# Alternating the order of the high and low weight passes in the tensor engine's turn loop

A Trainium2 kernel in raw Bass, reviewed for correctness before it was run.

## The reference

~~~python
import jax, jax.numpy as jnp
from jax import lax
import numpy as np
D_MODEL = 2048
BATCH = 1
SEQ = 256
DEPTH = 1
CTX_LEN = 256
GRID_W = 64
HEAD_DIM = 128
ATT_W = (3 * D_MODEL) // 4
N_Q_HEADS = ATT_W // HEAD_DIM
N_KV_HEADS = 4
Q_PER_KV = N_Q_HEADS // N_KV_HEADS
KV_W = N_KV_HEADS * HEAD_DIM
FNET_W = D_MODEL // 4
N_FNET_GROUPS = 4
FNET_GROUP = FNET_W // N_FNET_GROUPS
ROPE_THETA = 10000.0
ROPE_AXIS_DIM = HEAD_DIM // 2
ROPE_NFREQ = ROPE_AXIS_DIM // 2
Q_BLOCK = 128
EPS = 1e-6
OFF_Q = 0
OFF_K = OFF_Q + ATT_W
OFF_V = OFF_K + KV_W
OFF_ZA = OFF_V + KV_W
OFF_UB = OFF_ZA + ATT_W
OFF_ZB = OFF_UB + FNET_W
OFF_GA = OFF_ZB + FNET_W
OFF_GB = OFF_GA + D_MODEL
IN_W = OFF_GB + D_MODEL
R_ZA = 0
R_UB = OFF_UB - OFF_ZA
R_ZB = OFF_ZB - OFF_ZA
R_GA = OFF_GA - OFF_ZA
R_GB = OFF_GB - OFF_ZA
def _rmsnorm(x, g):
    xf = x.astype(jnp.float32)
    y = xf * lax.rsqrt(jnp.mean(xf * xf, axis=-1, keepdims=True) + EPS)
    return (y * g.astype(jnp.float32)).astype(x.dtype)
def _modulate(h, shift, scale):
    return h * (1 + scale) + shift
def _heads(p, lo, n_heads):
    b, n, _ = p.shape
    return p[..., lo:lo + n_heads * HEAD_DIM].reshape(b, n, n_heads, HEAD_DIM)
def _axial_rope_tables(n_tokens):
    rows = n_tokens // GRID_W
    row_pos = jnp.repeat(jnp.arange(rows, dtype=jnp.float32), GRID_W)
    col_pos = jnp.tile(jnp.arange(GRID_W, dtype=jnp.float32), rows)
    inv = ROPE_THETA ** (-jnp.arange(ROPE_NFREQ, dtype=jnp.float32) / ROPE_NFREQ)
    ang = jnp.stack([row_pos[:, None] * inv, col_pos[:, None] * inv], axis=1)
    return jnp.cos(ang), jnp.sin(ang)
def _rope(x, cos, sin):
    b, n, h, _ = x.shape
    xf = x.astype(jnp.float32).reshape(b, n, h, 2, 2, ROPE_NFREQ)
    x1, x2 = xf[..., 0, :], xf[..., 1, :]
    cc, ss = cos[None, :, None], sin[None, :, None]
    out = jnp.stack([x1 * cc - x2 * ss, x2 * cc + x1 * ss], axis=-2)
    return out.reshape(b, n, h, HEAD_DIM).astype(x.dtype)
def _attention(q, k, v):
    b, n = q.shape[:2]
    nblk = n // Q_BLOCK
    qb = q.reshape(b, nblk, Q_BLOCK, N_KV_HEADS, Q_PER_KV, HEAD_DIM).transpose(1, 0, 2, 3, 4, 5)
    def block(qi):
        s = jnp.einsum('bqhgd,bkhd->bhgqk', qi, k, preferred_element_type=jnp.float32)
        w = jax.nn.softmax(s, axis=-1).astype(v.dtype)
        return jnp.einsum('bhgqk,bkhd->bqhgd', w, v)
    o = lax.map(block, qb)
    return o.transpose(1, 0, 2, 3, 4, 5).reshape(b, n, ATT_W)
def _fourier_mix(u):
    b, n, _ = u.shape
    ug = u.astype(jnp.float32).reshape(b, n, N_FNET_GROUPS, FNET_GROUP)
    y = jnp.fft.fftn(ug, axes=(1, 3), norm="ortho").real
    return y.reshape(b, n, FNET_W).astype(u.dtype)
def _merge(p_rest, attn, w_pa, w_pb, w_o):
    z_a = p_rest[..., R_ZA:R_UB]
    u_b = p_rest[..., R_UB:R_ZB]
    z_b = p_rest[..., R_ZB:R_GA]
    g_a = jax.nn.sigmoid(p_rest[..., R_GA:R_GB])
    g_b = jax.nn.sigmoid(p_rest[..., R_GB:])
    y_a = (attn * jax.nn.silu(z_a)) @ w_pa
    y_b = (_fourier_mix(u_b) * jax.nn.silu(z_b)) @ w_pb
    return (g_a * y_a + g_b * y_b) @ w_o
def first_inputs(seed: int = 0) -> dict:
    key = jax.random.key(seed)
    ks = jax.random.split(key, 16)
    f32 = jnp.float32
    nrm = lambda k, shape, s: jax.random.normal(k, shape, f32) * s
    return {
        "x": nrm(ks[0], (BATCH, SEQ, D_MODEL), 1.0),
        "c": nrm(ks[1], (BATCH, D_MODEL), 1.0),
        "ctx": nrm(ks[2], (BATCH, CTX_LEN, D_MODEL), 1.0),
        "c_ctx": nrm(ks[3], (D_MODEL,), 1.0),
        "w_ada": nrm(ks[4], (DEPTH, D_MODEL, 3 * D_MODEL), D_MODEL ** -0.5),
        "b_ada": nrm(ks[5], (DEPTH, 3 * D_MODEL), 0.01),
        "norm_g": 1.0 + nrm(ks[6], (DEPTH, D_MODEL), 0.01),
        "w_in": nrm(ks[7], (DEPTH, D_MODEL, IN_W), D_MODEL ** -0.5),
        "q_norm_g": 1.0 + nrm(ks[8], (DEPTH, HEAD_DIM), 0.01),
        "k_norm_g": 1.0 + nrm(ks[9], (DEPTH, HEAD_DIM), 0.01),
        "w_proj_a": nrm(ks[10], (DEPTH, ATT_W, D_MODEL), ATT_W ** -0.5),
        "w_proj_b": nrm(ks[11], (DEPTH, FNET_W, D_MODEL), FNET_W ** -0.5),
        "w_out": nrm(ks[12], (DEPTH, D_MODEL, D_MODEL), D_MODEL ** -0.5),
        "final_g": 1.0 + nrm(ks[13], (D_MODEL,), 0.01),
    }
def first_block(x, c, ctx, c_ctx, w_ada, b_ada, norm_g, w_in, q_norm_g, k_norm_g,
              w_proj_a, w_proj_b, w_out, final_g):
    n_lat = x.shape[1]
    cos, sin = _axial_rope_tables(n_lat)
    q_scale = HEAD_DIM ** -0.5
    silu_c = jax.nn.silu(c)
    silu_cc = jax.nn.silu(c_ctx)
    xs, cs = x, ctx
    for l in range(DEPTH):
        last = l == DEPTH - 1
        w_l = w_in[l]
        shift, scale, gate = jnp.split(silu_c @ w_ada[l] + b_ada[l], 3, axis=-1)
        shift_c, scale_c, gate_c = jnp.split(silu_cc @ w_ada[l] + b_ada[l], 3, axis=-1)
        h = _modulate(_rmsnorm(xs, norm_g[l]), shift[:, None], scale[:, None])
        hc = _modulate(_rmsnorm(cs, norm_g[l]), shift_c, scale_c)
        pc_kv = hc @ w_l[:, OFF_K:OFF_ZA]
        kc = _rmsnorm(_heads(pc_kv, 0, N_KV_HEADS), k_norm_g[l])
        vc = _heads(pc_kv, KV_W, N_KV_HEADS)
        p = h @ w_l
        q = _rope(_rmsnorm(_heads(p, OFF_Q, N_Q_HEADS), q_norm_g[l]), cos, sin) * q_scale
        k = _rope(_rmsnorm(_heads(p, OFF_K, N_KV_HEADS), k_norm_g[l]), cos, sin)
        v = _heads(p, OFF_V, N_KV_HEADS)
        attn = _attention(q, jnp.concatenate([k, kc], axis=1), jnp.concatenate([v, vc], axis=1))
        y = _merge(p[..., OFF_ZA:], attn, w_proj_a[l], w_proj_b[l], w_out[l])
        new_xs = xs + gate[:, None] * y
        if not last:
            qc = _rmsnorm(_heads(hc @ w_l[:, OFF_Q:OFF_K], 0, N_Q_HEADS), q_norm_g[l]) * q_scale
            attn_c = _attention(qc, kc, vc)
            yc = _merge(hc @ w_l[:, OFF_ZA:], attn_c, w_proj_a[l], w_proj_b[l], w_out[l])
            cs = cs + gate_c * yc
        xs = new_xs
    return _rmsnorm(xs, final_g)
SB_HEADS = 16
SB_HEAD_DIM = 128
SB_BLOCK = 128
GDN_HEADS = 16
GDN_K_DIM = 128
GDN_V_DIM = 128
GDN_CONV = 4
GDN_CHUNK = 64
D_FF = -(-8 * D_MODEL // (3 * 256)) * 256
D_SB = SB_HEADS * SB_HEAD_DIM
D_GDN_K = GDN_HEADS * GDN_K_DIM
D_GDN_V = GDN_HEADS * GDN_V_DIM
D_GDN_QKV = 2 * D_GDN_K + D_GDN_V
IN_SPLITS = (D_SB, D_SB, D_SB, D_GDN_QKV, D_GDN_V, GDN_HEADS, GDN_HEADS, D_MODEL, D_MODEL)
IN_OFFSETS = tuple(int(o) for o in np.cumsum(IN_SPLITS)[:-1])
D_IN = int(sum(IN_SPLITS))
def _rms(x, w):
    xf = x.astype(jnp.float32)
    return xf * lax.rsqrt(jnp.mean(xf * xf, axis=-1, keepdims=True) + EPS) * w.astype(jnp.float32)
def _l2norm(x):
    return x * lax.rsqrt(jnp.sum(x * x, axis=-1, keepdims=True) + EPS)
def _heads_2(t, n, d):
    b, s, _ = t.shape
    return t.reshape(b, s, n, d).transpose(0, 2, 1, 3)
def _merge_heads(t):
    b, n, s, d = t.shape
    return t.transpose(0, 2, 1, 3).reshape(b, s, n * d)
def _causal_depthwise_conv(x, w):
    return lax.conv_general_dilated(
        x, w[:, None, :].astype(x.dtype), window_strides=(1,), padding=[(GDN_CONV - 1, 0)],
        dimension_numbers=('NWC', 'WIO', 'NWC'), feature_group_count=x.shape[-1])
def _stick_breaking(q, k, v):
    s_len, d = q.shape[2], q.shape[3]
    scale = d ** -0.5
    outs = []
    for i in range(s_len // SB_BLOCK):
        q0 = i * SB_BLOCK
        kend = q0 + SB_BLOCK
        z = jnp.einsum('bhqd,bhkd->bhqk', q[:, :, q0:kend], k[:, :, :kend]) * scale
        causal = jnp.arange(kend)[None, :] < (q0 + jnp.arange(SB_BLOCK))[:, None]
        log_1m = jnp.where(causal, jax.nn.log_sigmoid(-z), 0.0)
        after = lax.cumsum(log_1m, axis=3, reverse=True) - log_1m
        w = jnp.where(causal, jnp.exp(jax.nn.log_sigmoid(z) + after), 0.0)
        outs.append(jnp.einsum('bhqk,bhkd->bhqd', w, v[:, :, :kend]))
    return jnp.concatenate(outs, axis=2)
def _gated_delta_rule(q, k, v, g, beta):
    b, h, s_len, dk = q.shape
    dv = v.shape[-1]
    n, c = s_len // GDN_CHUNK, GDN_CHUNK
    q = q.reshape(b, h, n, c, dk)
    k = k.reshape(b, h, n, c, dk)
    v = v.reshape(b, h, n, c, dv)
    g = g.reshape(b, h, n, c)
    beta = beta.reshape(b, h, n, c)
    gc = jnp.cumsum(g, axis=-1)
    tril = jnp.tril(jnp.ones((c, c), dtype=bool))
    stril = jnp.tril(jnp.ones((c, c), dtype=bool), k=-1)
    diff = gc[..., :, None] - gc[..., None, :]
    decay = jnp.where(tril, jnp.exp(jnp.where(tril, diff, 0.0)), 0.0)
    kk = jnp.einsum('bhnrd,bhnid->bhnri', k, k)
    m = jnp.eye(c, dtype=q.dtype) + jnp.where(stril, beta[..., :, None] * kk * decay, 0.0)
    solve = lambda rhs: lax.linalg.triangular_solve(m, rhs, left_side=True, lower=True, unit_diagonal=True)
    w_v = solve(beta[..., None] * v)
    w_k = solve((beta * jnp.exp(gc))[..., None] * k)
    attn = jnp.einsum('bhnrd,bhnid->bhnri', q, k) * decay
    q_g = q * jnp.exp(gc)[..., None]
    k_dec = k * jnp.exp(gc[..., -1:] - gc)[..., None]
    g_last = jnp.exp(gc[..., -1])
    def step(state, xs):
        w_v_c, w_k_c, q_g_c, attn_c, k_dec_c, g_last_c = xs
        u = w_v_c - jnp.einsum('bhcd,bhde->bhce', w_k_c, state)
        o = jnp.einsum('bhcd,bhde->bhce', q_g_c, state) + jnp.einsum('bhcj,bhje->bhce', attn_c, u)
        state = g_last_c[..., None, None] * state + jnp.einsum('bhcd,bhce->bhde', k_dec_c, u)
        return state, o
    mv = lambda t: jnp.moveaxis(t, 2, 0)
    state0 = jnp.zeros((b, h, dk, dv), dtype=q.dtype)
    _, o = lax.scan(step, state0, (mv(w_v), mv(w_k), mv(q_g), mv(attn), mv(k_dec), mv(g_last)))
    return jnp.moveaxis(o, 0, 2).reshape(b, h, s_len, dv)
def second_inputs(seed: int = 0) -> dict:
    key = jax.random.key(seed)
    ks = jax.random.split(key, 20)
    f32 = jnp.float32
    nrm = lambda k, shape, s: jax.random.normal(k, shape, f32) * s
    gain = lambda k, shape: 1.0 + 0.02 * jax.random.normal(k, shape, f32)
    dt = jnp.exp(jax.random.uniform(ks[10], (DEPTH, GDN_HEADS), f32, np.log(1e-3), np.log(1e-1)))
    return {
        'x': nrm(ks[0], (BATCH, SEQ, D_MODEL), 1.0),
        'c': nrm(ks[1], (BATCH, D_MODEL), 1.0),
        'w_mod': nrm(ks[2], (DEPTH, D_MODEL, 6 * D_MODEL), 0.5 * D_MODEL ** -0.5),
        'b_mod': nrm(ks[3], (DEPTH, 6 * D_MODEL), 0.02),
        'norm1_w': gain(ks[4], (DEPTH, D_MODEL)),
        'w_in': nrm(ks[5], (DEPTH, D_MODEL, D_IN), D_MODEL ** -0.5),
        'q_norm_w': gain(ks[6], (DEPTH, SB_HEAD_DIM)),
        'k_norm_w': gain(ks[7], (DEPTH, SB_HEAD_DIM)),
        'conv_w': nrm(ks[8], (DEPTH, GDN_CONV, D_GDN_QKV), GDN_CONV ** -0.5),
        'a_log': jnp.log(jax.random.uniform(ks[9], (DEPTH, GDN_HEADS), f32, 1.0, 16.0)),
        'dt_bias': dt + jnp.log(-jnp.expm1(-dt)),
        'o_norm_w': gain(ks[11], (DEPTH, GDN_V_DIM)),
        'p_a': nrm(ks[12], (DEPTH, D_SB, D_MODEL), D_SB ** -0.5),
        'p_b': nrm(ks[13], (DEPTH, D_GDN_V, D_MODEL), D_GDN_V ** -0.5),
        'w_out': nrm(ks[14], (DEPTH, D_MODEL, D_MODEL), D_MODEL ** -0.5),
        'norm2_w': gain(ks[15], (DEPTH, D_MODEL)),
        'w_gate': nrm(ks[16], (DEPTH, D_MODEL, D_FF), D_MODEL ** -0.5),
        'w_up': nrm(ks[17], (DEPTH, D_MODEL, D_FF), D_MODEL ** -0.5),
        'w_down': nrm(ks[18], (DEPTH, D_FF, D_MODEL), D_FF ** -0.5),
    }
def second_block(x, c, w_mod, b_mod, norm1_w, w_in, q_norm_w, k_norm_w, conv_w, a_log, dt_bias,
              o_norm_w, p_a, p_b, w_out, norm2_w, w_gate, w_up, w_down):
    f32 = jnp.float32
    bsz, s_len, _ = x.shape
    h = x.astype(f32)
    c_act = jax.nn.silu(c.astype(f32))
    for l in range(DEPTH):
        mod = c_act @ w_mod[l].astype(f32) + b_mod[l].astype(f32)
        shift1, scale1, gate1, shift2, scale2, gate2 = [t[:, None, :] for t in jnp.split(mod, 6, axis=-1)]
        u = _rms(h, norm1_w[l]) * (1.0 + scale1) + shift1
        proj = u @ w_in[l].astype(f32)
        qa, ka, va, qkv_b, z_b, b_b, a_b, gate_a, gate_b = jnp.split(proj, IN_OFFSETS, axis=-1)
        qa = _rms(_heads_2(qa, SB_HEADS, SB_HEAD_DIM), q_norm_w[l])
        ka = _rms(_heads_2(ka, SB_HEADS, SB_HEAD_DIM), k_norm_w[l])
        va = _heads_2(va, SB_HEADS, SB_HEAD_DIM)
        o_a = _merge_heads(_stick_breaking(qa, ka, va))
        qkv_b = jax.nn.silu(_causal_depthwise_conv(qkv_b, conv_w[l]))
        qb, kb, vb = jnp.split(qkv_b, (D_GDN_K, 2 * D_GDN_K), axis=-1)
        qb = _l2norm(_heads_2(qb, GDN_HEADS, GDN_K_DIM)) * (GDN_K_DIM ** -0.5)
        kb = _l2norm(_heads_2(kb, GDN_HEADS, GDN_K_DIM))
        vb = _heads_2(vb, GDN_HEADS, GDN_V_DIM)
        beta = jax.nn.sigmoid(b_b).transpose(0, 2, 1)
        g = (-jnp.exp(a_log[l].astype(f32)) * jax.nn.softplus(a_b + dt_bias[l].astype(f32))).transpose(0, 2, 1)
        o_b = _gated_delta_rule(qb, kb, vb, g, beta)
        o_b = _rms(o_b, o_norm_w[l]) * jax.nn.silu(_heads_2(z_b, GDN_HEADS, GDN_V_DIM))
        o_b = _merge_heads(o_b)
        merged = (jax.nn.sigmoid(gate_a) * (o_a @ p_a[l].astype(f32))
                  + jax.nn.sigmoid(gate_b) * (o_b @ p_b[l].astype(f32)))
        h = h + gate1 * (merged @ w_out[l].astype(f32))
        u = _rms(h, norm2_w[l]) * (1.0 + scale2) + shift2
        ff = jax.nn.silu(u @ w_gate[l].astype(f32)) * (u @ w_up[l].astype(f32))
        h = h + gate2 * (ff @ w_down[l].astype(f32))
    return h.astype(x.dtype)
def setup_inputs(seed=0):
    out = dict(first_inputs(seed))
    for name, value in second_inputs(seed + 1).items():
        if name != "x":
            out[name + "_2"] = value
    return out
def reference(
    x, c, ctx, c_ctx, w_ada, b_ada, norm_g, w_in, q_norm_g, k_norm_g, w_proj_a, w_proj_b, w_out,
    final_g, c_2, w_mod_2, b_mod_2, norm1_w_2, w_in_2, q_norm_w_2, k_norm_w_2, conv_w_2,
    a_log_2, dt_bias_2, o_norm_w_2, p_a_2, p_b_2, w_out_2, norm2_w_2, w_gate_2, w_up_2,
    w_down_2,
):
    x = first_block(
        x, c, ctx, c_ctx, w_ada, b_ada, norm_g, w_in, q_norm_g, k_norm_g, w_proj_a, w_proj_b,
        w_out, final_g,
    )
    return second_block(
        x, c_2, w_mod_2, b_mod_2, norm1_w_2, w_in_2, q_norm_w_2, k_norm_w_2, conv_w_2, a_log_2,
        dt_bias_2, o_norm_w_2, p_a_2, p_b_2, w_out_2, norm2_w_2, w_gate_2, w_up_2, w_down_2,
    )
_drawn_inputs = setup_inputs
def setup_inputs(seed=0):
    import zlib
    import numpy as np
    out = dict(_drawn_inputs(seed))
    spreads = {}
    factors = {'ctx': 3.473,
     'b_ada': 8.0,
     'norm_g': 8.0,
     'q_norm_g': 8.0,
     'k_norm_g': 8.0,
     'final_g': 5.395,
     'b_mod_2': 2.756,
     'norm1_w_2': 8.0,
     'q_norm_w_2': 26.307,
     'k_norm_w_2': 28.749,
     'o_norm_w_2': 8.0,
     'norm2_w_2': 8.0}
    for name, (base, spread) in spreads.items():
        noise = np.random.default_rng([zlib.crc32(name.encode()), seed]).standard_normal(out[name].shape)
        drawn = base * np.exp(spread * noise) if base else spread * noise
        out[name] = __import__('jax').numpy.asarray(drawn.astype(out[name].dtype))
    for name, factor in factors.items():
        out[name] = (out[name] * factor).astype(out[name].dtype)
    return out
~~~

## The kernel before

This version passed the check below.

Parts that the change does not touch are left out, as marked.

~~~python
import itertools
from collections import Counter
from contextlib import ExitStack
import numpy as np
import concourse.bass as bass
from concourse import mybir
ACT = mybir.ActivationFunctionType
ALU = mybir.AluOpType
AX = mybir.AxisListType
F32 = mybir.dt.float32
F32R = mybir.dt.float32r
BF16 = mybir.dt.bfloat16
I32 = mybir.dt.int32
EPS = 1e-6
QS = 128 ** -0.5
NR, NH, NL = 7, 5, 4
GROUPS = [(0, 1), (1, 1)] + [(k, 2) for k in range(2, 16, 2)]
C_C, C_CC, C_C2, C_BADA, C_NG, C_FG, C_BMOD, C_N1, C_N2 = 0, 16, 32, 48, 96, 112, 128, 224, 240
C_QG, C_KG, C_QN, C_KN, C_ON, C_EPS, C_E2, C_SEL, C_CONV = 256, 257, 258, 259, 260, 261, 262, 264, 272
C_E32 = C_CONV + 192
N_COLS = C_E32 + 32
M_SX, M_AX, M_SC, M_AC, M_GATE, M_MOD, M_A1, M_A2, M_ON, M_FG = 0, 1, 2, 3, 4, 5, 11, 12, 13, 14
K_ID, K_ONE, K_CT, K_ST, K_DFT, K_CS = 0, 128, 256, 512, 768, 1792
# ... lines 24 to 26 left out
SIGNALS = """pe_start pe_gemm pe_kv pe_att pe_four pe_mod pe_norm pe_shift pe_stick pe_ba pe_delta
# ... lines 28 to 32 left out
SHAPES = {"w1": (72, 128, 2048), "w_proj": (16, 128, 2048), "w_out": (16, 128, 2048), "w2": (144, 128, 2048), "w_ba": (128, 512),
# ... lines 34 to 91 left out
class Unit:
    def __init__(self, name, i, bank, rhs, kts, wide=False, late=None):
        self.name, self.i, self.bank, self.rhs, self.kts, self.wide, self.late = name, i, bank, rhs, kts, wide, late
        self.end = None
class Turn:
    def __init__(self, t, weights, tiles, narrow=False):
        self.t, self.weights, self.tiles, self.narrow = t, weights, tiles, narrow
        self.cols = 512 if narrow else 128 * len(tiles)
class Plan:
    def __init__(self, src):
        self.src, self.turns, self.ends, self.units = src, [], {}, {}
        self.mods, self.sums, self.rates = {}, {}, []
        self.build()
    def turn(self, rate, *args, **more):
        self.turns.append(Turn(len(self.turns), *args, **more))
        self.rates.append(rate)
# ... lines 108 to 133 left out
    def build(self):
# ... lines 135 to 163 left out
        self.turn(0, src["w_ba"], [(ba, kt) for kt in range(16)], narrow=True)
        self.finish(ba)
        ring = itertools.cycle((7, 6))
        rate = 0.16
# ... lines 168 to 174 left out
        def gate_a():
            n = next(gates2, None)
            if n is not None:
                single(0.5, "ga2", n, bank(), "u", w2[112 + n], two)
        for g in range(16):
# ... lines 180 to 206 left out
        self.pairs(0.25, [Unit("out2", n, (5, 4)[n], "m2", range(16)) for n in range(2)], lambda i: src["w_out2"][0:2])
        for n in range(2, 16):
            single(0.5 if n < 13 else 0, "out2", n, (5, 4, 7, 6)[n % 4], "m2", src["w_out2"][n], two)
        self.pairs(0, [Unit("wg0", i, (5, 4)[i], "raw2", range(16), late=i) for i in range(2)], lambda i: src["w_gate"][0:2])
        self.pairs(0, [Unit("wu0", 0, 1, "u2", range(16)), Unit("wu0", 1, 2, "u2", range(16)),
                       Unit("wg0", 2, 7, "u2", range(16)), Unit("wg0", 3, 6, "u2", range(16))],
                   lambda i: src["w_up"][0:2] if i == 0 else src["w_gate"][2:4])
        single(0.5, "wu0", 2, 5, "u2", src["w_up"][2], two)
        single(0.5, "wu0", 3, 4, "u2", src["w_up"][3], two)
        ring = itertools.cycle((7, 6))
        for half in range(2):
            for i in range(0 if half else 4, 22):
                single(0.5, f"wg{half}", i, bank(), "u2", src["w_gate"][22 * half + i], two)
                single(0.5, f"wu{half}", i, bank(), "u2", src["w_up"][22 * half + i], two)
            for n in range(16):
                single(0, f"wd{half}", n, bank(), f"ff{half}", src["w_down"][n, :, 2816 * half:2816 * half + 2816], (8, 7, 7))
        e = self.end("out1", 15)
        at = e + 19
        for h in range(16):
            at = max(self.end("gk", h), at)
            self.base("delta", h, at)
            at += 14
        for h in range(16):
            self.base("stick", h, (e + 11, e + 20, e + 29, e + 38)[h] if h < 4 else self.end("sk", h) + 3)
            self.base("turned", h, self.end("sv", h) + (2, 6, 7, 2)[min(h, 3)])
            self.base("key", h, (e + 10, e + 20, e + 25, e + 36)[h] if h < 4 else self.end("sk", h) + 2)
        self.place_mods()
    def place_mods(self):
        src = self.src
        secs = [(M_GATE, 0, C_BADA + 32, src["w_ada"], 0)]
        secs += [(M_MOD + s, 1, C_BMOD + 16 * s, src["w_mod"], 2048 * s) for s in (1, 0, 2, 4, 3, 5)]
        credit, t, gap = 0.0, 0, 0
        for slot, vec, bias, w, at in secs:
            for kt in range(16):
                for half in range(2):
                    while credit < 1 or t < gap:
                        credit += self.rates[t]
                        t += 1
                    credit -= 1
                    c = at + 1024 * half
                    self.mods.setdefault(t - 1, []).append(
                        (slot, vec, kt, half, w[128 * kt:128 * kt + 128, c:c + 1024]))
            at = t - 1
            while any(self.due(at, *x) for x in (("q", 2), ("ub", 2), ("stick",), ("stick", 1), ("stick", 2), ("stick", 3), ("stick", 8))):
                at += 1
            self.sums[at] = (slot, bias)
            self.ends["mod", slot] = at
            gap = at + 3
def block_kernel(nc, src, out):
    es = ExitStack()
    marks = Marks({name: es.enter_context(nc.semaphore(name)) for name in SIGNALS})
    tell, lands, on = marks.tell, marks.lands, marks.on
    plan = Plan({k: np.broadcast_to(np.float32(0), v) for k, v in SHAPES.items()})
    TURNS, due, N = plan.turns, plan.due, len(plan.turns)
    E1, E2, DOWN0, LAST = (plan.end(*x) for x in (("out1", 15), ("out2", 15), ("wd0", 15), ("wd1", 15)))
    base = 16512
    place = lambda name, shape, dtype, at: nc.alloc_sbuf_tensor_at(name, shape, dtype, offset=base + at)
    at = 0
    RAW = [place(f"raw{i}", [128, 1024], F32, at + 4096 * i) for i in range(NR)]
    at += 4096 * NR
    HI = [place(f"whi{i}", [128, 1024], F32R, at + 4096 * i) for i in range(NH)]
    at += 4096 * NH
    LO = [place(f"wlo{i}", [128, 1024], F32R, at + 4096 * i) for i in range(NL)]
    at += 4096 * NL
    a_h = at
    HL = place("act", [128, 2, 2, 16, 256], F32R, at)
    H, L = HL[:, 0, :, :, :], HL[:, 1, :, :, :]
    XS = place("xs", [128, 16, 256], F32, a_h + 16384)
    at += 65536
    a_c = at
    XC = place("xc", [128, 16, 512], F32, a_c)
    KT = place("k_t", [128, 4, 512], F32, a_c)
    V = place("v_tok", [128, 4, 512], F32, a_c + 8192)
    PB = [place(f"prob{i}", [128, 2, 512], F32, a_c + 16384 + 4096 * i) for i in range(2)]
    PTB = [place(f"prob_t{i}", [128, 4, 256], F32, a_c + 24576 + 4096 * i) for i in range(2)]
    KS = [place(f"k_swap{i}", [128, 256], F32, a_c + 24576 + 1024 * i) for i in range(2)]
    MHL = place("m_act", [128, 2, 16, 256], F32R, a_c)
    MH, ML = MHL[:, 0, :, :], MHL[:, 1, :, :]
    MA = place("merge_a", [128, 16, 256], F32, a_c)
    OB = place("out_b", [128, 16, 256], F32, a_c + 16384)
    HR = place("h_res", [128, 16, 256], F32, a_c + 16384)
    FHL = place("ff_act", [128, 2, 6, 256], F32R, a_c)
    FH, FL = FHL[:, 0, :, :], FHL[:, 1, :, :]
    c1 = lambda name, i, n=256, dtype=F32: place(name, [128, n], dtype, a_c + 1024 * i)
    SBX, SBS, SBY, SBW, SBK, SBT = (c1(f"sb_{x}", i) for i, x in enumerate("xsywkt"))
    SBV = [c1(f"sb_v{i}", 6 + i) for i in range(2)]
    SBZ, SBL, SBA = (c1(f"sb_{x}", 8 + 2 * i, 384) for i, x in enumerate("zla"))
    SBAR, SBH = c1("sb_ar", 12, 384, F32R), c1("sb_h", 14, 384, F32R)
    at += 32768
    ACC = place("acc", [128, 2048], F32, at)
    CW = place("c_wide", [128, 16, 32], F32, at)
# ... lines 298 to 300 left out
    KB = place("kb", [128, 256], BF16, at + 1024 + 4 * (N_K2 - 256))
    at += 8192
    COLS = place("cols", [128, N_COLS], F32, at)
    at += 4 * N_COLS
    MOD = place("mod", [128, 16, 16], F32, at)
    CA = place("c_act", [128, 2, 16], F32, at + 1024 + 256)
    ONER = place("one_r", [128, 128], F32R, at + 1024 + 384)
    TRIR = place("tri_r", [128, 128], F32R, at + 1024 + 896)
    at += 1024 + 1408
    BETA = place("beta", [128, 2, 16], F32, at)
    G = place("g", [128, 2, 16], F32, at + 128)
    GB = place("g_bias", [128, 3, 16], F32, at + 256)
    EA = place("ea", [128, 16], F32, at + 448)
    DTB = place("dtb", [128, 16], F32, at + 512)
    at += 576
    SM = [place(f"small{i}", [128, 8], F32, at + 32 * i) for i in range(16)]
    at += 1024
    SH = place("shift", [128, 16, 2], F32R, at)
# ... lines 319 to 321 left out
    NROW, NV, NY, NW = (t(f"norm_{x}", 2 * i, 512) for i, x in enumerate("rvyw"))
    ROWS = [t(f"rows{i}", 8 + 2 * i, 512) for i in range(2)]
    U0 = [t(f"u0_{i}", 12 + i) for i in range(4)]
    U1 = [t(f"u1_{i}", 16 + i) for i in range(4)]
    BIG = t("big", 20)
    KSQ = [t(f"k_sq{i}", 2 * i, 512) for i in range(2)]
    KG = [t(f"k_g{i}", 4 + 2 * i, 512) for i in range(2)]
    KY, KW = t("k_y", 8, 512), t("k_w", 10, 512)
    VT = [t(f"v_t{i}", k, 512) for i, k in enumerate((12, 14, 23))]
    QG = [t(f"q_g{i}", 16 + i) for i in range(2)]
    QSQ = t("q_sq", 18)
    QSW = t("q_sw", 19)
    ZX = [t(f"z_x{i}", 20 + i) for i in range(2)]
    ZW = t("z_w", 22)
    FA, UB = t("f_a", 0, 512), t("u_b", 2)
    GA = [t(f"g_a{i}", 4 + i) for i in range(2)]
    GG = [t(f"g_b{i}", 6 + i) for i in range(2)]
    PX = [t(f"p_x{i}", 8 + i) for i in range(2)]
    PY = [t(f"p_y{i}", 10 + i) for i in range(2)]
    OSQ = [t(f"o_sq{i}", 12 + 2 * i, 512) for i in range(2)]
    OSUM, RV, RY, RW = (t(f"o_{x}", 16 + 2 * i, 512) for i, x in enumerate(("sum", "rv", "ry", "rw")))
    OPU = [t(f"op_u{i}", i) for i in range(4)]
    KQ = t("kq", 0, 512)
    SA = [t(f"s_a{i}", 2 + 2 * i, 512) for i in range(2)]
    DT = t("d_t", 6, 384)
    LT = t("l_t", 7.5, 128)
    SB = [t(f"s_b{i}", 8 + i) for i in range(2)]
    IX = [t(f"i_x{i}", 10 + i) for i in range(2)]
    IT = [t(f"i_t{i}", 12 + i) for i in range(2)]
    CY, CTH, GSQ, GCB, VV, UU = (t(x, 14 + i) for i, x in enumerate(("c_y", "c_th", "g_sq", "g_cb", "v_v", "u_u")))
    ZG = [t(f"z_g{i}", 20 + i) for i in range(2)]
    ZGW = t("z_gw", 22)
    XP = t("x_p", 23, 260)
    PM = t("p_m", 24.25, 128)
    KEEP = t("keep", 24.75)
# ... lines 357 to 359 left out
    BSQ = [t(f"b_sq{i}", 10 + i) for i in range(2)]
    BSUM, BY, BV, BW = (t(f"b_{x}", 12 + i) for i, x in enumerate(("sum", "y", "v", "w")))
    BPU = [t(f"b_pu{i}", 16 + i) for i in range(4)]
    WG = [t(f"w_g{i}", i) for i in range(6)]
    WU = [t(f"w_u{i}", 6 + i) for i in range(2)]
    WT = t("w_t", 8)
    DO = [t(f"d_o{i}", 20 + i) for i in range(4)]
    PS = [es.enter_context(nc.psum_tensor(f"ps{i}", [128, 512], F32)) for i in range(8)]
# ... lines 368 to 380 left out
    X = {"x1": lambda kt: HL[:, :, 0, kt, :], "u": lambda kt: HL[:, :, 0, kt, :], "raw": lambda kt: HL[:, :, 0, kt, :], "m2": lambda kt: HL[:, :, 0, kt, :],
# ... lines 382 to 384 left out
    S = [(j, i) for j, (k, n) in enumerate(GROUPS) for i in range(4 if n == 1 else 8)]
    s_at = {x: i for i, x in enumerate(S)}
    s_tiles = _s_tiles()
    KV = _kv_tiles()
    kv_at = lambda j, part=0: j if j < 2 else 2 + 2 * (j - 2) + part
    LOADS = []
# ... lines 391 to 420 left out
    def sp(e):
        e.dma_start(COLS[:, :], src["cols"]).then_inc(*lands("cols_in", "cols"))
        e.dma_start(K1[:, 0:256], src["k1"][:, 0:256]).then_inc(*lands("k1_in", "k1"))
        for i, kts in enumerate((slice(0, 2), slice(2, 6), slice(6, 10), slice(10, 14), slice(14, 16))):
            e.dma_start(XC[:, kts, :], src["xc"][:, kts, :]).then_inc(*lands(f"xc_in{i}", "xc", i))
        for r, (source, cols, label) in enumerate(LOADS):
            if r >= NR:
# ... lines 428 to 435 left out
    def pe(e):
# ... lines 437 to 442 left out
        def flip(o, i):
            return e.transpose(o, i, ident)
        def scale_rows(j, tiles):
            b = PS[6 if j == 1 else 7]
            c = 128 * GROUPS[j][1]
# ... lines 448 to 465 left out
        def kv(j, part, count, first=0):
            i = kv_at(j, part)
            u0, m, k0, n = KV[i]
            hi, lo = HI[i % NH], LO[i % NL]
            e.wait_ge(*on("hi", i))
            for kt in range(k0, k0 + n):
                e.wait_ge(*on("x1", kt))
            for x in range(first, first + count):
                u = u0 + x
                o = both(PS[u][:, :])
                if j == 0 and u == 5:
                    e.wait_ge(*on("norm_rows"))
                if j == 0 and u == 6:
                    e.wait_ge(*on("cols_taken", 1))
                for k in range(n):
                    kt = k0 + k
                    at = 128 * (n * x + k)
                    mm(o, hi[:, at:at + 128], L[:, :, kt, :], kt == 0, False)
                    mm(o, hi[:, at:at + 128], H[:, :, kt, :], False, False)
                if x == first:
                    e.wait_ge(*on("lo", i))
                for k in range(n):
                    kt = k0 + k
                    at = 128 * (n * x + k)
                    p = mm(o, lo[:, at:at + 128], H[:, :, kt, :], False, kt == 15)
                if x == m - 1:
                    p.then_inc(*tell("pe_gemm", "w_done", i))
                elif j == 8:
                    p.then_inc(*tell("pe_kv", "kv_done", u))
        e.wait_ge(*on("k1"))
# ... lines 496 to 503 left out
        mm(PS[6][:, :], ones, NROW[:, :], True, True).then_inc(*tell("pe_start", "norm_sum"))
        scale_rows(0, [1, 2, 3])
        e.wait_ge(*on("norm_v"))
        pick(0)
        scale_rows(1, [0, 1])
        scale_rows(1, [2, 3])
        kv(0, 0, 3)
        pick(1)
        kv(0, 0, 4, 3)
        scale_rows(2, range(4))
        kv(1, 0, 4)
        scale_rows(2, range(4, 8))
        kv(1, 0, 1, 4)
        pick(2)
        kv(1, 0, 2, 5)
        for j in range(3, 9):
            scale_rows(j, range(4))
            kv(j - 1, 0, 3)
            scale_rows(j, range(4, 8))
            kv(j - 1, 1, 1)
            pick(j)
            kv(j - 1, 1, 3, 1)
        kv(8, 0, 3)
        kv(8, 1, 4)
        held[7] = [("cols_taken", 8)]
        held[0], held[1], held[2], held[3] = ([("kv_k", i)] for i in range(4))
        held[4], held[5], held[6] = ([("kv_v", i)] for i in range(3))
        for turn in TURNS:
            t, n = turn.t, 16 + turn.t
            hi, lo = HI[n % NH], LO[n % NL]
            e.wait_ge(*on("hi", n))
            for j, (u, kt) in enumerate(turn.tiles):
                if turn.narrow:
                    break
                if kt == u.kts[0]:
                    claim(u.bank)
                b, w = PS[u.bank], hi[:, 128 * j:128 * j + 128]
                e.wait_ge(*on(u.rhs, kt)) if not u.wide else None
                if u.wide:
                    mm(both(b[:, :]), w, L[:, :, kt, :], kt == u.kts[0], False)
                    mm(both(b[:, :]), w, H[:, :, kt, :], False, False)
                else:
                    mm(both(b[:, :]), w, X[u.rhs](kt), kt == u.kts[0], False)
            for kvi in range(4):
                if t == 2 * kvi + 1:
                    b = 2 if kvi == 3 else 0
                    claim(b)
                    e.wait_ge(*on("kv_sq", kvi))
                    mm(PS[b][:, :], ones, KSQ[kvi % 2][:, :], True, True).then_inc(*tell("pe_kv", "kv_sum", kvi))
                    held[b] = [("kv_var", kvi)]
            for k, kvi in enumerate((2, 0, 3, 1)):
                if t == 2 + 2 * k:
                    claim(4)
                    e.wait_ge(*on("kv_v", kvi))
                    vt = VT[k % 3]
                    for x in range(4):
                        p = flip(PS[4][:, 128 * x:128 * x + 128], vt[:, 128 * x:128 * x + 128])
                    p.then_inc(*tell("pe_kv", "kv_flip", kvi))
                    held[4] = [("v", kvi)]
            for h in due(t, "q", 2):
                claim(5)
                e.wait_ge(*on("q_sq", h))
                mm(PS[5][:, 0:1], QSQ[:, 0:128], one, True, True)
                mm(PS[5][:, 1:2], QSQ[:, 128:256], one, True, True).then_inc(*tell("pe_att", "q_sum", h))
                held[5] = [("q_var", h)]
            for h in due(t, "q", 5):
                e.wait_ge(*on("q_rope", h))
                e.wait_ge(*on("k_t", h // 3))
                for i in range(2):
                    claim(i)
# ... lines 574 to 605 left out
            for g in due(t, "ub", 5):
                claim(4)
                e.wait_ge(*on("f_a", g))
                for i in range(2):
                    for x in range(2):
                        c = K_DFT + 512 * i + 256 * x
                        p = mm(PS[4][:, 0:256], FA[:, 256 * i + 128 * x:256 * i + 128 * x + 128], K1[:, c:c + 256],
                               i == 0 and x == 0, i == 1 and x == 1)
                p.then_inc(*tell("pe_four", "f_out", g))
                held[4] = [("w_full", 12 + g)]
# ... lines 616 to 691 left out
            for _ in due(t, "ba"):
                claim(1)
                e.wait_ge(*on("lo", n))
                o = PS[1][0:32, 0:256]
                for kt in range(16):
# ... lines 697 to 700 left out
                    p = mm(o, lo[:, w], H[:, 0, kt, :], False, kt == 15)
                p.then_inc(*tell("pe_gemm", "w_done", n))
            for _ in due(t, "ba", 2):
                claim(0)
# ... lines 705 to 739 left out
            for h in due(t, "delta", 5):
# ... lines 741 to 745 left out
                mm(PS[c][:, :], KQ[:, 0:128], KQ[:, :], True, True)
                mm(both(PS[c + 1][:, 0:256]), KQ[:, 128:256], both(KQ[:, :])[:, :, 128:256], True, True)
                mm(PS[c + 1][:, 256:257], GSQ[:, 0:128], one, True, True)
                mm(PS[c + 1][:, 257:258], GSQ[:, 128:256], one, True, True).then_inc(*tell("pe_delta", "g_prod", h))
# ... lines 750 to 775 left out
                e.wait_ge(*on("g_u", h, 0))
                mm(PS[c + 1][:, 0:128], SA[h % 2][:, 128:256], UU[:, 0:128], True, True).then_inc(*tell("pe_delta", "g_next", h))
                held[c + 1] = [("g_rest", h)]
            for h in due(t, "delta", 26):
                c = 2 * (h % 2)
                claim(c)
                e.wait_ge(*on("g_rest", h))
                e.wait_ge(*on("g_tx", h))
                mm(PS[c][:, 0:128], IT[h % 2][:, 0:128], VV[:, 128:256], True, True).then_inc(*tell("pe_delta", "g_u1", h))
                held[c] = [("g_u", h, 1)]
            for h in due(t, "delta", 27):
                c = 2 * (h % 2)
                claim(c + 1)
                e.wait_ge(*on("g_u", h, 1))
                mm(PS[c + 1][:, 0:128], SA[h % 2][:, 256:384], UU[:, 0:128], True, True)
                mm(PS[c + 1][:, 128:256], SA[h % 2][:, 384:512], UU[:, 0:128], True, False)
                mm(PS[c + 1][:, 128:256], SB[h % 2][:, 128:256], UU[:, 128:256], False, True).then_inc(*tell("pe_delta", "g_o", h))
                held[c + 1] = [("g_scaled", h)]
            for h in due(t, "delta", 31):
                c = 2 * (h % 2)
                claim(c)
                e.wait_ge(*on("g_scaled", h))
                flip(PS[c][:, 0:128], UU[:, 0:128])
                flip(PS[c][:, 128:256], UU[:, 128:256]).then_inc(*tell("pe_delta", "g_out", h))
                held[c] = [("g_ob", h)]
            if turn.narrow:
                continue
            e.wait_ge(*on("lo", n))
            for j, (u, kt) in enumerate(turn.tiles):
                b, w = PS[u.bank], slice(128 * j, 128 * j + 128)
                if u.late is not None:
                    name = "u" if u.rhs == "raw" else "u2"
                    if kt == 0 and u.late == 0:
                        claim(3)
                        e.wait_ge(*on("shift", name))
                    o = PS[3][:, 2 * u.late:2 * u.late + 2]
                    mm(o, hi[:, w], SH[:, kt, :], kt == 0 and u.late == 0, False)
                    p = mm(o, lo[:, w], SH[:, kt, :], False, kt == 15 and u.late == 1)
                    if kt == 15 and u.late == 1:
                        p.then_inc(*tell("pe_shift", "shift_sum", name))
                        held[3] = [("offset", name)]
                if u.wide:
                    p = mm(both(b[:, :]), lo[:, w], H[:, :, kt, :], False, kt == u.kts[-1])
                else:
                    p = mm(b[:, 256:512], lo[:, w], X[u.rhs](kt)[:, 0, :], False, kt == u.kts[-1])
                if kt == u.kts[-1]:
                    held[u.bank] = [("taken", u.name, u.i) if not u.wide else ("kv_v", u.i)]
            p.then_inc(*tell("pe_gemm", "w_done", n))
    def kv_end(u):
        return on("w_done", kv_at(8, u // 3)) if u in (2, 6) else on("kv_done", u)
    def act(e):
        table = [None]
        def run(o, i, func, **more):
            if func == ACT.Tanh:
                table[0] = "tanh"
            return e.activation(o, i, func, **more)
        def copy(o, i, scale=1.0):
            return e.activation(o, i, ACT.Copy, scale=scale)
        def ln_table():
            if table[0] != "ln":
                table[0] = "ln"
                e.preload_act_table_set("natural_log_exp_and_others")
        def hi(n, r, cols):
            e.wait_ge(*landed(r))
            if n >= NH:
                e.wait_ge(*on("w_done", n - NH))
            copy(HI[n % NH][:, 0:cols], raw(r)[:, 0:cols]).then_inc(*tell("act_hi", "hi", n))
        def hi_turn(t):
            if t < N:
                hi(16 + t, w_raw[t], TURNS[t].cols)
        def hi_kv(j, part=0):
            i = kv_at(j, part)
            hi(i, kv_raw[i], 128 * KV[i][1] * KV[i][3])
        def taken(name, i, o, *busy):
            u = plan.units[name, i]
            e.wait_ge(*on("w_done", 16 + u.end))
            for label in busy:
                e.wait_ge(*on(*label))
            copy(o[:, 0:256], PS[u.bank][:, 0:256]).then_inc(*tell("act_join", "half", name, i))
# ... lines 855 to 861 left out
        e.wait_ge(*on("cols"))
        for i, c in enumerate((C_C, C_CC, C_C2)):
            run(BIG[:, 16 * i:16 * i + 16], col(c, 16), ACT.Tanh, scale=0.5).then_inc(*tell("act_start", "c_tanh", i))
        e.wait_ge(*on("k1"))
# ... lines 866 to 920 left out
        for t in range(N + 4):
# ... lines 922 to 949 left out
            for x, name in enumerate(("gq", "gk", "gv")):
                for h in due(t, name, 1):
                    e.wait_ge(*on("conv", *conv_before(x, h)))
                    u = plan.units[name, h]
                    e.wait_ge(*on("w_done", 16 + u.end))
                    copy(XP[:, 4:260], PS[u.bank][:, 0:256]).then_inc(*tell("act_join", "half", name, h))
            for h in due(t, "gz", 1):
# ... lines 957 to 983 left out
            for n in due(t, "out2", 1):
# ... lines 985 to 989 left out
                run(sq[:, :], x, ACT.Square).then_inc(*tell("act_out", "b_sq", n))
                e.wait_ge(*on("scale", "u2"))
                copy(H[:, 1, n, :], x, scale=MOD[:, M_A2, n:n + 1]).then_inc(*tell("act_out", "raw2_hi", n))
            for h in due(t, "delta", 9):
# ... lines 994 to 1082 left out
            for at_, k, kvi in ((0, 0, 2), (1, 1, 0), (2, 2, 3), (4, 3, 1)):
                if t == at_:
                    if kvi == 3:
                        e.wait_ge(*on("w_done", 16 + 1))
                    else:
                        e.wait_ge(*kv_end(4 + kvi))
# ... lines 1089 to 1123 left out
            for h in due(t, "q", 9):
                e.wait_ge(*on("w_full", h))
                if h == 0:
                    e.wait_ge(*on("w_done", 16 + 1))
                copy(H[:, 1, h, :], ZX[h % 2][:, :]).then_inc(*tell("act_att", "w_hi", h))
            for g in due(t, "ub", 6):
# ... lines 1130 to 1140 left out
            for i, (last, kts) in enumerate((("pa", slice(0, 2)), ("pa", slice(2, 12)), ("pb", slice(12, 16)))):
                if t == plan.end(last, 15) + 1:
                    e.wait_ge(*on("w_done", 16 + t - 1))
                    v = src["xc"].rearrange("p k (s t) -> p k s t", s=2)
                    e.dma_start(XS[:, kts, :], v[:, kts, 0, :]).then_inc(*lands(f"xs_in{i}", "xs", i))
            if t == E1:
                ln_table()
# ... lines 1148 to 1159 left out
            for name, end, o, place_, slot in (("u", E1, H[:, 0, :, :], OPU, M_MOD), ("u2", E2, H[:, 1, :, :], BPU, M_MOD + 3)):
                for kt in operands_at(t - end):
                    e.wait_ge(*on("w_done", 16 + end + 1 + kt // 4))
                    e.wait_ge(*on("op_full", name, kt))
                    run(o[:, kt, :], place_[kt % 4][:, :], ACT.Identity, bias=MOD[:, slot, kt:kt + 1]).then_inc(
# ... lines 1165 to 1172 left out
            for slot, name in ((M_MOD, "u"), (M_MOD + 3, "u2")):
                if t == plan.ends["mod", slot] + 1:
                    e.wait_ge(*on("mod", slot))
                    if name == "u2":
                        e.wait_ge(*on("shift_sum", "u"))
                    copy(SH[:, :, 0], MOD[:, slot, :]).then_inc(*tell("act_bound", "shift_hi", name))
            if t == E1 + 3:
                e.wait_ge(*on("f_out", 3))
# ... lines 1181 to 1192 left out
            for h in due(t, "sq", 1):
                e.wait_ge(*(on("taken", "sq", h) if h else on("fixed", "u", 0)))
                run(SBS[:, :], SBX[:, :], ACT.Square).then_inc(*tell("act_stick", "sb_sq", h)) if h else None
            for h in due(t, "sk", 1):
                if h:
# ... lines 1198 to 1226 left out
            for _ in due(t, "ba", 1):
                e.wait_ge(*on("w_done", 16 + t - 1))
                copy(UU[0:32, :], PS[1][0:32, 0:256]).then_inc(*tell("act_ba", "ba_row"))
            for _ in due(t, "ba", 2):
# ... lines 1231 to 1281 left out
            for h in ob_at(t):
                e.wait_ge(*on("g_ob", h))
                e.wait_ge(*on("w_done", 16 + plan.end("pa2", 15)))
                copy(H[:, 1, h, :], OB[:, h, :]).then_inc(*tell("act_merge", "ob_hi", h))
            for n in due(t, "gb2", 1):
                e.wait_ge(*on("taken", "gb2", n))
                run(GB2[n % 8][:, :], GB2[n % 8][:, :], ACT.Tanh, scale=0.5).then_inc(*tell("act_merge", "gb2", n))
            for n in m2_at(t):
                e.wait_ge(*on("mb", n))
                e.wait_ge(*on("w_done", 16 + plan.end("gb2", 15)))
                copy(H[:, 0, n, :], MA[:, n, :], 0.5).then_inc(*tell("act_merge", "m2_hi", n))
            if t == plan.end("pa2", 15) + 12:
                e.wait_ge(*on("ob", 15))
                e.dma_start(HR[:, :, :], spill).then_inc(*lands("h_in", "h"))
            for half in range(2):
# ... lines 1297 to 1301 left out
                for i in due(t, f"wu{half}", 2):
                    k = 22 * half + i
                    e.wait_ge(*on("ff_full", k))
                    if half:
                        e.wait_ge(*on("w_done", 16 + DOWN0))
                    o = H[:, 0, i, :] if i < 16 else FH[:, i - 16, :]
                    copy(o, WG[k % 6][:, :], 0.5).then_inc(*tell("act_ff", "ff_hi", half, i))
            for k in range(2):
                if t == E2 + 10 + k:
                    e.wait_ge(*on("fixed", "u2", k))
                    wg_tanh(e, run, k)
            for n in due(t, "wd1", 1):
# ... lines 1314 to 1341 left out
    def dve(e):
        def tt(o, a, b, op):
            return e.tensor_tensor(o, a, b, op)
        def ts(o, a, s, op, s2=None, op2=None):
            return e.tensor_scalar(o, a, s, None, op) if op2 is None else e.tensor_scalar(o, a, s, s2, op, op2)
        def stt(o, a, s, b, op, op2, **more):
            return e.scalar_tensor_tensor(o, a, s, b, op, op2, **more)
        def lo(n, r, cols):
            e.wait_ge(*on("hi", n))
            if n >= NL:
                e.wait_ge(*on("w_done", n - NL))
            h = HI[n % NH][:, 0:cols]
            tt(LO[n % NL][:, 0:cols], raw(r)[:, 0:cols], h.bitcast(F32), ALU.subtract).then_inc(*tell("dve_lo", "lo", n))
        def lo_kv(j, part=0):
            i = kv_at(j, part)
# ... lines 1357 to 1452 left out
        for t in range(N + 4):
# ... lines 1454 to 1476 left out
            for name, res, slot in (("out1", XS, M_GATE), ("out2", HR, M_MOD + 2), ("wd0", HR, M_MOD + 5), ("wd1", HR, M_MOD + 5)):
                for n in due(t, name, 1):
                    u = plan.units[name, n]
                    x, g, b = res[:, n, :], MOD[:, slot, n:n + 1], PS[u.bank]
                    e.wait_ge(*on("w_done", 16 + u.end))
                    e.wait_ge(*on("mod", slot))
                    if name == "out1":
# ... lines 1484 to 1494 left out
            for slot in mod_due(t - 1):
# ... lines 1496 to 1515 left out
                if slot == M_MOD + 4:
                    e.wait_ge(*on("mod", slot))
                    stt(MOD[:, M_A2, :], o, 1.0, col(C_N2, 16), ALU.add, ALU.mult).then_inc(*tell("dve_mod", "scale", "u2"))
                if slot in (M_MOD, M_MOD + 3):
                    name = "u" if slot == M_MOD else "u2"
                    e.wait_ge(*on("shift_hi", name))
                    tt(SH[:, :, 1], o, SH[:, :, 0].bitcast(F32), ALU.subtract).then_inc(*tell("dve_mod", "shift", name))
            for h in due(t, "q", 3):
                qg = QG[h % 2]
# ... lines 1525 to 1679 left out
            for name, end, units in (("u", E1, (("sq", 0), ("sk", 0))), ("u2", E2, (("wg0", 0), ("wg0", 1)))):
                if t == end + 5:
                    sm = SM[8]
                    e.wait_ge(*on("shift_sum", name))
                    e.tensor_copy(sm[:, 0:4], PS[3][:, 0:4]).then_inc(*tell("dve_bound", "offset", name))
                    e.wait_ge(*on("offset", name))
                    tt(sm[:, 4:6], sm[:, 0:4:2], sm[:, 1:4:2], ALU.add).then_inc(*tell("dve_bound", "offset_sum", name))
                    e.wait_ge(*on("root", name))
# ... lines 1688 to 1748 left out
            for h in due(t, "delta", 5):
# ... lines 1750 to 1762 left out
                tt(both(SA[h % 2][:, :]), both(ba[:, :]), two(DT[:, 0:256]), ALU.mult)
                tt(both(SB[h % 2][:, :]), both(b2[:, 0:256]), two(DT[:, 256:384]), ALU.mult).then_inc(*tell("dve_delta", "g_sb", h))
            for h in due(t, "delta", 25):
                e.wait_ge(*on("g_next", h))
# ... lines 1767 to 1853 left out
    def inverse_start(e, tt, stt, h):
# ... lines 1855 to 1858 left out
        if h > 1:
            e.wait_ge(*on("g_u1", h - 2))
        tt(both(tm[:, :]), two(LT[:, :]), both(k2(K_M1, 256)), ALU.mult).then_inc(*tell("dve_delta", "g_m1", h))
        e.wait_ge(*on("g_m1", h))
        tt(both(tm[:, :]), two(ident), both(tm[:, :]), ALU.subtract).then_inc(*tell("dve_delta", "g_m2", h))
        e.wait_ge(*on("g_m2", h))
        e.transpose(x[:, :], tm[:, :]).then_inc(*tell("dve_delta", "g_x", h, 0))
# ... lines 1866 to 1874 left out
    def pool(e):
# ... lines 1876 to 1888 left out
        for t in range(N + 4):
            for h in due(t, "q", 2):
                sm = SM[h % 3]
                e.wait_ge(*on("q_var", h))
                rsqrt(sm[:, 2:4], sm[:, 0:2], sm[:, 4:6], "pool_att", ("q", h))
                e.tensor_scalar(sm[:, 2:4], sm[:, 2:4], QS, None, ALU.mult).then_inc(*tell("pool_att", "q_root", h))
            if t == E1 + 12:
                e.wait_ge(*on("u", 15))
                e.memset(XP[:, 0:4], 0.0).then_inc(*tell("pool_zero", "conv", "pad"))
            for h in due(t, "key"):
                sm = SM[9 + h % 2]
                e.wait_ge(*on("sb_kvar", h))
                rsqrt(sm[:, 2:4], sm[:, 0:2], sm[:, 4:6], "pool_stick", ("sk", h))
                e.tensor_scalar(sm[:, 2:4], sm[:, 2:4], QS, None, ALU.mult).then_inc(*tell("pool_stick", "sb_rk", h))
            for h in due(t, "delta", 5):
                s1, s2 = SM[4 + h % 2], SM[6 + h % 2]
# ... lines 1905 to 1911 left out
                e.wait_ge(*on("g_beta", h))
                e.tensor_scalar(c1, c1, 0.25, None, ALU.mult).then_inc(*tell("pool_delta", "g_c1", h))
                e.wait_ge(*on("g_c1", h))
                e.tensor_tensor(c2, c1, rk, ALU.mult).then_inc(*tell("pool_delta", "g_c2", h))
                e.wait_ge(*on("g_ik", h))
                e.tensor_scalar(fq, rq, 0.5 * QS, None, ALU.mult).then_inc(*tell("pool_delta", "g_coef", h))
            for h in due(t, "delta", 27):
                s1, s2 = SM[4 + h % 2], SM[6 + h % 2]
# ... lines 1920 to 1954 left out
def _constants():
# ... lines 1956 to 1960 left out
    pos = np.stack([np.repeat(np.arange(4.0), 64), np.tile(np.arange(64.0), 4)])
# ... lines 1962 to 1983 left out
def _lay_out(x):
# ... lines 1985 to 2030 left out
    cols[:, C_E32:C_E32 + 32] = np.tile(np.eye(32), (4, 1))
# ... lines 2032 to 2035 left out
def kernel(**inputs):
# ... lines 2037 to 2041 left out
    src = {k: nc.dram_tensor("in_" + k, v.shape, F32, kind="ExternalInput").ap() for k, v in arrays.items()}
    src["spill"] = nc.dram_tensor("spill", (128, 16, 256), F32).ap()
    src["scratch"] = nc.dram_tensor("scratch", (16, 256), F32).ap()
    out = nc.dram_tensor("out_0_dram", (2048, 256), F32, kind="ExternalOutput").ap()
# ... lines 2046 to 2049 left out
~~~

## The change

Each turn multiplies the rounded weight (`HI`) and its remainder (`LO`) by the activations in two passes, with the attention, stick and delta work between them. The change moves the passes into helpers `high` and `low`. In `Plan.build` it marks every second eligible turn `low_first`, so that the low passes of neighbouring turns lie side by side. Turns that open an accumulation, that are wide, late or narrow, or that belong to the phases named in `busy`, keep the old order.

~~~diff
--- before.py
+++ after.py
@@ -230,8 +230,14 @@
             self.base("stick", h, (e + 11, e + 20, e + 29, e + 38)[h] if h < 4 else self.end("sk", h) + 3)
             self.base("turned", h, self.end("sv", h) + (2, 6, 7, 2)[min(h, 3)])
             self.base("key", h, (e + 10, e + 20, e + 25, e + 36)[h] if h < 4 else self.end("sk", h) + 2)
         self.place_mods()
+        busy = (*(x + y for x in "sg" for y in "qkvz"), "q", "za", "v", "ba")
+        low = False
+        for turn in self.turns:
+            begins = turn.narrow or any(u.name in busy or u.wide or u.late is not None or kt == u.kts[0] for u, kt in turn.tiles)
+            turn.low_first = low and not begins
+            low = not turn.narrow and not turn.low_first
     def place_mods(self):
         src = self.src
         secs = [(M_GATE, 0, C_BADA + 32, src["w_ada"], 0)]
         secs += [(M_MOD + s, 1, C_BMOD + 16 * s, src["w_mod"], 2048 * s) for s in (1, 0, 2, 4, 3, 5)]
@@ -527,24 +533,54 @@
         kv(8, 1, 4)
         held[7] = [("cols_taken", 8)]
         held[0], held[1], held[2], held[3] = ([("kv_k", i)] for i in range(4))
         held[4], held[5], held[6] = ([("kv_v", i)] for i in range(3))
+        def high(turn, last):
+            n = 16 + turn.t
+            hi, p = HI[n % NH], None
+            e.wait_ge(*on("hi", n))
+            for j, (u, kt) in enumerate(turn.tiles):
+                if kt == u.kts[0]:
+                    claim(u.bank)
+                b, w = PS[u.bank], hi[:, 128 * j:128 * j + 128]
+                if u.wide:
+                    mm(both(b[:, :]), w, L[:, :, kt, :], kt == u.kts[0], False)
+                    p = mm(both(b[:, :]), w, H[:, :, kt, :], False, False)
+                else:
+                    e.wait_ge(*on(u.rhs, kt))
+                    p = mm(both(b[:, :]), w, X[u.rhs](kt), kt == u.kts[0], last and kt == u.kts[-1])
+            return p
+        def low(turn, last):
+            n = 16 + turn.t
+            hi, lo, p = HI[n % NH], LO[n % NL], None
+            e.wait_ge(*on("lo", n))
+            for j, (u, kt) in enumerate(turn.tiles):
+                b, w = PS[u.bank], slice(128 * j, 128 * j + 128)
+                if u.late is not None:
+                    name = "u" if u.rhs == "raw" else "u2"
+                    if kt == 0 and u.late == 0:
+                        claim(3)
+                        e.wait_ge(*on("shift", name))
+                    o = PS[3][:, 2 * u.late:2 * u.late + 2]
+                    mm(o, hi[:, w], SH[:, kt, :], kt == 0 and u.late == 0, False)
+                    p = mm(o, lo[:, w], SH[:, kt, :], False, kt == 15 and u.late == 1)
+                    if kt == 15 and u.late == 1:
+                        p.then_inc(*tell("pe_shift", "shift_sum", name))
+                        held[3] = [("offset", name)]
+                if u.wide:
+                    p = mm(both(b[:, :]), lo[:, w], H[:, :, kt, :], False, last and kt == u.kts[-1])
+                else:
+                    p = mm(b[:, 256:512], lo[:, w], X[u.rhs](kt)[:, 0, :], False, last and kt == u.kts[-1])
+            return p
         for turn in TURNS:
             t, n = turn.t, 16 + turn.t
             hi, lo = HI[n % NH], LO[n % NL]
-            e.wait_ge(*on("hi", n))
-            for j, (u, kt) in enumerate(turn.tiles):
-                if turn.narrow:
-                    break
-                if kt == u.kts[0]:
-                    claim(u.bank)
-                b, w = PS[u.bank], hi[:, 128 * j:128 * j + 128]
-                e.wait_ge(*on(u.rhs, kt)) if not u.wide else None
-                if u.wide:
-                    mm(both(b[:, :]), w, L[:, :, kt, :], kt == u.kts[0], False)
-                    mm(both(b[:, :]), w, H[:, :, kt, :], False, False)
-                else:
-                    mm(both(b[:, :]), w, X[u.rhs](kt), kt == u.kts[0], False)
+            if turn.narrow:
+                e.wait_ge(*on("hi", n))
+            elif turn.low_first:
+                low(turn, False)
+            else:
+                high(turn, False)
             for kvi in range(4):
                 if t == 2 * kvi + 1:
                     b = 2 if kvi == 3 else 0
                     claim(b)
@@ -799,29 +835,13 @@
                 flip(PS[c][:, 128:256], UU[:, 128:256]).then_inc(*tell("pe_delta", "g_out", h))
                 held[c] = [("g_ob", h)]
             if turn.narrow:
                 continue
-            e.wait_ge(*on("lo", n))
-            for j, (u, kt) in enumerate(turn.tiles):
-                b, w = PS[u.bank], slice(128 * j, 128 * j + 128)
-                if u.late is not None:
-                    name = "u" if u.rhs == "raw" else "u2"
-                    if kt == 0 and u.late == 0:
-                        claim(3)
-                        e.wait_ge(*on("shift", name))
-                    o = PS[3][:, 2 * u.late:2 * u.late + 2]
-                    mm(o, hi[:, w], SH[:, kt, :], kt == 0 and u.late == 0, False)
-                    p = mm(o, lo[:, w], SH[:, kt, :], False, kt == 15 and u.late == 1)
-                    if kt == 15 and u.late == 1:
-                        p.then_inc(*tell("pe_shift", "shift_sum", name))
-                        held[3] = [("offset", name)]
-                if u.wide:
-                    p = mm(both(b[:, :]), lo[:, w], H[:, :, kt, :], False, kt == u.kts[-1])
-                else:
-                    p = mm(b[:, 256:512], lo[:, w], X[u.rhs](kt)[:, 0, :], False, kt == u.kts[-1])
+            p = high(turn, True) if turn.low_first else low(turn, True)
+            p.then_inc(*tell("pe_gemm", "w_done", n))
+            for u, kt in turn.tiles:
                 if kt == u.kts[-1]:
                     held[u.bank] = [("taken", u.name, u.i) if not u.wide else ("kv_v", u.i)]
-            p.then_inc(*tell("pe_gemm", "w_done", n))
     def kv_end(u):
         return on("w_done", kv_at(8, u // 3)) if u in (2, 6) else on("kv_done", u)
     def act(e):
         table = [None]
~~~

## The check

The check is the build for the chip, then a run in the instruction-level simulator with its race detector on. The run must end, and the outputs must be finite and agree with the reference within bounds. The ways it can end:

A. it passes
B. a data race: two accesses to the same memory (SBUF, PSUM or DRAM) that nothing orders, a PSUM bank conflict among them
C. a semaphore race: a wait that different increments can meet, or an increment or clear that is not ordered with a wait and can change what the wait sees
D. deadlock or hang: instructions wait on each other for ever, whether the build finds the cycle, the simulator stops, or the run times out
E. NaN or inf turns up in an output or on the way
F. wrong values: finite, but they differ from the reference by more than the check allows
G. a read of memory that was never written or still holds another tile's data, or an access out of bounds
H. the build refuses the kernel: no space, an operand or instruction that the hardware rules do not allow, or a check of the builder such as low-precision accumulation
I. the chip stops the program with an error

## The review, before the run

**Operands of the reordered pass (most doubtful).** Before the change, every non-wide tile went through `e.wait_ge(*on(u.rhs, kt))` in the high pass. The low pass ran later on the same engine and needed no operand wait of its own. `high` keeps that wait.

In a `low_first` turn `low` waits only on `on("lo", n)`, which covers the weight remainder. It then reads `X[u.rhs](kt)[:, 0, :]`, the H half of the activation. In a `low_first` turn that read now comes before the turn's operand waits. It is safe only if some earlier wait already covers those `kt`.

- `ga`, `gb`, `ub` and other x1 units: `kv` already waited for every `x1` index. Safe.
- Later `wg`/`wu` singles: every `u2` index was waited for by earlier units. Safe.
- `wd0`, `wd1`: the split is (8, 7, 7), and only the middle turn (`kt` 8–14) goes low-first. Those `ff` tiles are many turns old, and the fresh ones (15–21) go high-first. Probably safe.
- `out2` 0 and 1: with 1024 weight columns, a paired turn appears to hold two units of four `kt`. The turns then cover `kt` 0–3 (begins, high), 4–7 (low), 8–11 (high) and 12–15 (low). The last one reads `m2` 12–15 with no wait. ACT writes them with `copy(H[:, 0, n, :], MA[:, n, :], 0.5)` after `mb`, only shortly before.
- `wu0` 0/1 interleaved with `wg0` 2/3 on `u2`: E2+5 and E2+6 begin. If the two pairs alternate, E2+7, E2+9 and E2+11 are low-first on `kt` 4–7, 8–11 and 12–15. These are the first uses of those tiles. ACT writes them as `run(o[:, kt, :], place_[kt % 4][:, :], ACT.Identity, ...)` into `H[:, 1, :, :]`, over the `raw2` values. The writes wait on the raw reads and on `op_full`, which appears to need the norm's root, so they come turn by turn in this same window. `u` and `u2` share `operands_at`, and the pool waits for `u` 15 only at E1+12.

**Could `lo` order it by transitivity?** DVE's `lo(n)` waits for `hi(n)` and `w_done` of `n - NL`, with NL = 4. The weights are split ahead of use, likely up to three turns. DVE at about E2+4 would then make the remainder for E2+7, before it has waited for the `u2` tiles 4–7. Nothing in `lo` names an activation. The loop lines that place `lo` are hidden, so this is a route by which the order could survive.

The old bytes there are finite `raw2` or `u` values. The fault would therefore show as an unordered ACT write against a PE read, before any comparison of outputs.

**PSUM flags.** `begins` excludes any turn with `kt == u.kts[0]`, so outside the narrow turn the start flag on a unit's own bank is always in a high pass over all 512 columns. The PSUM page of the Trainium skill says later matmuls without that flag accumulate where the bits are set. A low pass into `b[:, 256:512]` therefore adds. The stop flag is set only in the turn's second pass, through `last`. Safe.

**Bank claims.** `claim(u.bank)` stays at the first tile, and `held` is set after the last pass. Late units are excluded from `low_first`, so the claim of bank 3 and `shift_sum` are unchanged. Safe.

**Counts.** There is one `w_done` per non-narrow turn, on the last matmul of the second pass. The narrow `ba` turn keeps its own increment and still waits on `hi`. Safe.

**Weight buffers.** `HI` and `LO` are refilled after `w_done` of `n - 5` and `n - 4`, which now follows both passes in either order. Safe.

**Deadlock.** A low-first turn needs `lo(n)` before its middle work. That would hang only if DVE made `lo(n)` after waiting on that same middle work. Splitting at least one turn ahead rules this out, and the `busy` phases keep the old order.

**Numerics and shapes.** The same products go to the same columns, and only the order of the fp32 sums changes. Safe.

Least trust: `low`, when called as `low(turn, False)` on the first `u2` and `m2` consumers.

A 0.13, B 0.77, C 0.01, D 0.04, E 0.01, F 0.02, G 0.01, H 0.01, I 0.00

Forecast: B

## The result

The version read memory that it had not written, or went out of bounds.

~~~text
RuntimeError: Attempt to read data for sbuf tensor m_act_76 (id: 33) accessed memory that's potentially conflicting with
  - v_tok_69 (line 269, 
~~~

## The repair

A later version passed the same check. Against the failing version:

~~~diff
--- before.py
+++ after.py
@@ -563,18 +563,19 @@
                     o = PS[3][:, 2 * u.late:2 * u.late + 2]
                     mm(o, hi[:, w], SH[:, kt, :], kt == 0 and u.late == 0, False)
                     p = mm(o, lo[:, w], SH[:, kt, :], False, kt == 15 and u.late == 1)
                     if kt == 15 and u.late == 1:
                         p.then_inc(*tell("pe_shift", "shift_sum", name))
                         held[3] = [("offset", name)]
                 if u.wide:
                     p = mm(both(b[:, :]), lo[:, w], H[:, :, kt, :], False, last and kt == u.kts[-1])
                 else:
+                    e.wait_ge(*on(u.rhs, kt))
                     p = mm(b[:, 256:512], lo[:, w], X[u.rhs](kt)[:, 0, :], False, last and kt == u.kts[-1])
             return p
         for turn in TURNS:
             t, n = turn.t, 16 + turn.t
             hi, lo = HI[n % NH], LO[n % NL]
             if turn.narrow:
                 e.wait_ge(*on("hi", n))
             elif turn.low_first:
                 low(turn, False)
~~~

## Why

**The fault.** Before the change, the high pass ran first in every turn that was not narrow. For a non-wide tile it issued `e.wait_ge(*on(u.rhs, kt))` before its matmul. The low pass came later on the same engine and relied on that wait.

The change makes some turns run `low(turn, False)` first. `low` waits on `on("lo", n)`, which covers the weight remainder. It then goes straight to `p = mm(b[:, 256:512], lo[:, w], X[u.rhs](kt)[:, 0, :], ...)`. The operand wait stayed in `high`, which in such a turn comes only after the middle work. Unless some earlier wait, the one on `lo` included, already covers that `kt`, the tensor engine reads an operand whose production nothing orders before it.

**How the message comes about.** The refused read is of `m_act`. That is `MHL`, shape `[128, 2, 16, 256]` in F32R, placed at `a_c`.

- One `kt` of one half takes 256 × 4 = 1024 bytes per partition, so `MH` spans bytes 0 to 16383 from `a_c`.
- `V` (`v_tok`) is `[128, 4, 512]` in F32 at `a_c + 8192`, so it spans bytes 8192 to 16383.
- The overlap in the `MH` half is exactly `kt` 8 to 15. `KT` lies under `kt` 0 to 7.

The low pass takes index 0 of the operand, which for an operand in `MHL` would be `MH`. So the read falls within `kt` 8 to 15, on bytes that still hold the token values of attention, and the simulator refuses bytes that belong to another tensor. The refusal comes before those bytes are rewritten through `m_act`, and before any comparison of outputs.

The `begins` rule fits this range. The turn that opens a unit stays high-first, so only a later turn of the unit can be low-first. A 2048-column weight row holds sixteen 128-column tiles. If `two` splits it 8 and 8, the second turn of a single unit is `kt` 8 to 15. In paired units it would be a later group of four.

**The repair.** It adds one line in the non-wide branch of `low`: `e.wait_ge(*on(u.rhs, kt))`. `high` uses the same signal before it reads both halves of the operand, so it also covers the half that `low` reads. This cures the fault: the read now follows its producer, and the checker is not bypassed. In a high-first turn the line is redundant. In a low-first turn the wait in `high` becomes the redundant one.

The repair does not touch the `last` flags, the `begins` rule, the single `w_done` increment, the moved `held` update or the `late` branch. The version with them unchanged passed, so they did not cause the failure. The wide branch gets no wait; wide units are excluded from `low_first`.

**What is not settled.** The message is cut off. It names neither the reading instruction nor the unit, and other conflicting tensors may follow `v_tok`. The lines of `X` that show an `MHL` operand, the lines that write `MH`, and the turns before `ba` are left out. `out1` is the likely consumer, since `XS` is its residual and `out2` uses `m2` in `HL`, but this is an inference. Whether the `u2` and `m2` reads would also have failed is not run. Keeping the affected units out of `low_first` through `busy` would be another cure, also not run.

## On a chip

By the code it could do harm on a chip too: the tensor engine could multiply the weight remainders by old `V` values and add the products to the sum, with no semaphore to stop it. The skill page on the architecture says that engines are synchronised only through semaphores. How large the error would be, and whether real timing would expose it, is not shown; the remainders are small, so the result could be only slightly wrong.

## The review in hindsight

The review named the cause: `low` "reads `X[u.rhs](kt)[:, 0, :]`" with no operand wait, and it put the least trust in `low(turn, False)`, though on the first `u2` and `m2` consumers. It then chose another letter.

The forecast rests on "The old bytes there are finite `raw2` or `u` values. The fault would therefore show as an unordered ACT write against a PE read". That fits `u2` and `m2`, whose old and new bytes both lie in the one tensor `act`, though it was not run. The step that went wrong is letting it stand for every operand. The list of consumers stops at x1, `u2`, `m2` and `ff`, and never asks what `out1` reads.

The placements were in view. `MHL = place("m_act", ...)` starts at `a_c`, on top of `k_t`, `v_tok` and the `prob` buffers, which are separate tensors. For an operand there, an early read can meet bytes of another tensor, which is case G. Asking of each first consumer "whose bytes lie there before the producer writes?" would have moved weight from B to G.

The checks on PSUM flags, bank claims, `w_done` counts and deadlock were right: the repair left all of those lines alone and the kernel passed.

## What to carry to other kernels

When two passes over the same operands are swapped, list every wait that the old first pass made on behalf of the second, and put each one in whichever pass can now run first. Check this for the first consumer of every operand, because later units can hide the gap behind waits already made. For a read that may come early, look up the placement of the buffer. If its bytes were last written through another tensor at the same address, the simulator can refuse the read as stale memory, and no race need be reported first.
